# A change to a kernel

A Trainium2 kernel in Tile for eight cores. Each change is traced through the code before it is run; then its result is given, and at the end why.

## The inputs

From the reference program:

~~~python
D_MODEL = 1024
BATCH = 1
SEQ = 1024
DEPTH = 1
CHUNK = 64
N_MEM = 256
MIX_WIDTH = D_MODEL
N_GROUPS = 4
GROUP_WIDTH = MIX_WIDTH // N_GROUPS
HEAD_DIM = 64
N_HEADS_A = GROUP_WIDTH // HEAD_DIM
N_HEADS_C = GROUP_WIDTH // HEAD_DIM
N_HEADS_D = GROUP_WIDTH // HEAD_DIM
CONV_WIDTH_A = 4
POOL_WINDOWS = (2, 4, 8, 16)
POOL_GROUP = GROUP_WIDTH // len(POOL_WINDOWS)
LORA_DECAY = 64
LORA_ICLR = 64
Q_BLOCK = 128
N_MEM_HEADS = 4
MEM_HEAD_DIM = D_MODEL // N_MEM_HEADS
NORM_EPS = 1e-6
GN_EPS = 64e-5
MLSTM_F_BIAS = (3.0, 6.0)
FOX_F_BIAS = (1.0, 4.0)
IN_OFFSETS = {name: sum(s for _, s in IN_LAYOUT[:i]) for i, (name, _) in enumerate(IN_LAYOUT)}
IN_SPLITS = tuple(IN_OFFSETS[name] for name, _ in IN_LAYOUT[1:])
N_IN = sum(s for _, s in IN_LAYOUT)
MU_WIDTH = 3 * GROUP_WIDTH + LORA_DECAY + LORA_ICLR
MU_SPLITS = (GROUP_WIDTH, 2 * GROUP_WIDTH, 3 * GROUP_WIDTH, 3 * GROUP_WIDTH + LORA_DECAY)
kernel_name = "hybrid_parallel_group_streaming_encoder"
~~~

The reference program's inputs, by name, type and shape, before any split over the cores:

~~~text
x: bfloat16 [1, 1024, 1024]
mem: bfloat16 [1, 256, 1024]
pre_norm_g: bfloat16 [1, 1024]
post_norm_g: bfloat16 [1, 1024]
w_in: bfloat16 [1, 1024, 3724]
b_in: bfloat16 [1, 3724]
conv_a: bfloat16 [1, 4, 512]
norm_a_g: bfloat16 [1, 256]
pool_w: bfloat16 [1, 4, 64, 64]
pool_scale: bfloat16 [1, 256]
shift_mu_c: bfloat16 [1, 896]
decay_w0: bfloat16 [1, 256]
decay_w2: bfloat16 [1, 64, 256]
iclr_a0: bfloat16 [1, 256]
iclr_a2: bfloat16 [1, 64, 256]
key_k: bfloat16 [1, 256]
key_a: bfloat16 [1, 256]
bonus_u: bfloat16 [1, 256]
gn_c_g: bfloat16 [1, 256]
gn_c_b: bfloat16 [1, 256]
qk_norm_d: bfloat16 [1, 2, 64]
w_out: bfloat16 [1, 1024, 1024]
mem_norm_g: bfloat16 [1024]
xattn_pre_g: bfloat16 [1, 1024]
xattn_post_g: bfloat16 [1, 1024]
xattn_wq: bfloat16 [1, 1024, 1024]
xattn_wkv: bfloat16 [1, 1024, 2048]
xattn_wo: bfloat16 [1, 1024, 1024]
~~~

## The kernel

This version passes the check below. Parts that the changes do not touch are left out, as marked.

~~~python
import math
from contextlib import ExitStack
import ml_dtypes
import numpy as np
import concourse.bass as bass
from concourse import mybir
AF = mybir.ActivationFunctionType
OP = mybir.AluOpType
AX = mybir.AxisListType
f32 = mybir.dt.float32
bf = mybir.dt.bfloat16
NEG = -1e30
CL = -80.0
REF = 38.8
HEADS = ("core_a", "core_b")
ALL = [list(range(8))]
A_Q, A_K, A_V, A_I, A_F, A_Z = 0, 256, 512, 768, 772, 776
B_X, B_Z = 1032, 1288
C_R, C_K, C_V, C_W, C_A, C_Z = 1544, 1800, 2056, 2312, 2376, 2440
D_Q, D_K, D_V, D_F, D_Z = 2696, 2952, 3208, 3464, 3468
def input_shard_spec():
    h1 = (None, HEADS)
    return {
        "norm_a_g": h1, "pool_scale": h1, "decay_w0": h1, "iclr_a0": h1, "key_k": h1, "key_a": h1,
        "bonus_u": h1, "gn_c_g": h1, "gn_c_b": h1,
        "pool_w": (None, HEADS, None, None),
        "decay_w2": (None, None, HEADS), "iclr_a2": (None, None, HEADS),
        "xattn_wq": (None, None, HEADS), "xattn_wo": (None, HEADS, None),
        "mem": (None, "hbm", None),
    }
def _const_table():
    i = np.arange(128)
    r, c = i[:, None], i[None, :]
    blk = (r // 16) == (c // 16)
    cols = {}
    cols["ident"] = (r == c).astype(np.float32)
    cols["sublk"] = ((r < c) & blk).astype(np.float32)
    cols["ui"] = (r <= c).astype(np.float32)
    cols["su"] = (r < c).astype(np.float32)
    cols["ui2"] = cols["ui"]
    cols["md"] = ((r > c) & blk).astype(np.float32)
    cols["mo"] = ((r > c) & ~blk).astype(np.float32)
    cols["mbst"] = np.where(r > c, NEG, 0.0)
    cols["mbts"] = np.where(c > r, NEG, 0.0)
    cols["bones"] = ((r // 64) == (c // 64)).astype(np.float32)
    off, parts, o = {}, [], 0
    for k, v in cols.items():
        off[k] = (o, v.shape[1])
        o += v.shape[1]
        parts.append(v)
    return np.concatenate(parts, 1).astype(ml_dtypes.bfloat16), off
def _core_table():
    out = np.zeros((8, 128, 4 * 128 + 4), np.float32)
    t = np.arange(128)
    for pid in range(8):
        g, par = pid // 2, pid % 2
        win = (2, 4, 8, 16)[g]
        d = t[None, :] - t[:, None]
        main = ((d >= 0) & (d < win)) / float(win) - (d == 0)
        cnt = np.minimum(t + 1, win)[None, :]
        first = ((d >= 0) & (d < win)) / cnt - (d == 0)
        dp = d + 128
        prev = ((dp >= 0) & (dp < win)) / float(win)
        out[pid, :, 0:128] = main if par else first
        out[pid, :, 128:256] = main
        out[pid, :, 256:384] = prev * par
        out[pid, :, 384:512] = prev
        out[pid, :, 512] = par
        out[pid, :, 513] = NEG * (1 - par)
    return out.astype(ml_dtypes.bfloat16)
def kernel(tc, ins, outs):
    nc = tc.nc
    es = ExitStack()
    with es:
        es.enter_context(nc.allow_low_precision(reason="bf16 activations"))
        _body(tc, nc, ins, outs, es)
def _body(tc, nc, ins, outs, es):
    V, S, G, T = nc.vector, nc.scalar, nc.gpsimd, nc.tensor
    sp = es.enter_context(tc.sbuf_pool(name="sb", bufs=1))
    pp = es.enter_context(tc.psum_pool(name="ps", bufs=1))
    share = {
        "ev": ("x", 1), "x_my": ("xr", 1), "xr": ("xr", 1), "xh": ("WKa", 1), "WKa": ("WKa", 1), "h1": ("j2", 1), "rb": ("cqt", 1), "Wout": ("x", 1), "hT": ("hT", 1), "P2": ("hT", 1), "oall": ("hT", 1),
        "W3": ("W3", 1), "row": ("W3", 1), "crow": ("wqT", 1), "tail": ("W3", 1), "wqT": ("wqT", 1), "x1": ("wqT", 1), "Wt": ("Wt", 1), "gg": ("Wt", 1),
        "Wc": ("Wc", 1), "MS": ("Wc", 1), "Wa": ("Wa", 1), "zth": ("Wa", 1), "Wd": ("Wd", 1), "yT": ("Wd", 1),
        "dtmp": ("dtmp", 1), "yt": ("dtmp", 1), "U": ("U", 1), "zz": ("U", 1), "cat": ("dkl", 1), "dkl": ("dkl", 1), "cqt": ("cqt", 1), "dql": ("cqt", 1),
    }
    for n in ("X1", "D2", "D2T", "X2", "D4", "D4T", "R0", "X3", "D8", "X4", "E_", "ET", "R1", "E2", "E2T", "R2", "E4T", "R3"):
        share[n] = ("lv", 9)
    for n in ("cau", "cqu", "dku", "dks", "dkr", "dqu", "dqs", "dqr"):
        share[n] = ("t1", 4)
    for n in ("sqa", "sqc", "bng", "twt"):
        share[n] = ("t2", 2)
    def sb(name, shape, dt=bf):
        if name in share:
            return sp.tile(list(shape), dt, name=name, tag=share[name][0], bufs=share[name][1])
        return sp.tile(list(shape), dt, name=name)
    nbufs = {"c": 3, "ad": 2, "m": 2}
    cnt = [0]
    def ps(tag, dt=f32, cols=None):
        cnt[0] += 1
        return pp.tile([128, cols or (512 if dt == f32 else 1024)], dt, name=f"ps{cnt[0]}", tag=tag, bufs=nbufs[tag])
    def act(out, in_, func, **kw):
        return S.activation(out=out, in_=in_, func=func, **kw)
    def sigmoid(out, u, t):
        act(t, u, AF.Exp, scale=-1.0)
        act(t, t, AF.Ln, bias=cst[0:t.shape[0], 4:5])
        act(out, t, AF.Exp, scale=-1.0)
    S.preload_act_table_set("natural_log_exp_and_others")
    pid = nc.partition_id()
    hd = pid // 2
    par = pid % 2
    ctab_np, coff = _const_table()
    ctab_d = nc.inline_tensor(ctab_np, name="ctab")
    ptab_d = nc.inline_tensor(_core_table(), name="ptab")
    rowsA = sb("rowsA", [24, 128])
    S.dma_start(out=rowsA[0:8, :], in_=ins["pre_norm_g"][0].rearrange("(k p) -> k p", p=128))
    S.dma_start(out=rowsA[8:16, :], in_=ins["mem_norm_g"].rearrange("(k p) -> k p", p=128))
    S.dma_start(out=rowsA[16:24, :], in_=ins["xattn_pre_g"][0].rearrange("(k p) -> k p", p=128))
    xin = ins["x"]
    ct = sb("ct", list(ctab_np.shape))
    ctd = nc.sync.dma_start(out=ct[:], in_=ctab_d[:, :])
    RB, RMU, RS, RQK, RG = 0, 3724, 4620, 4940, 5068
    row = sb("row", [1, 5324])
    crow = sb("crow", [1, 2048])
    S.dma_start(out=row[:, RB:RMU], in_=ins["b_in"][:, :])
    S.dma_start(out=row[:, RMU:RS], in_=ins["shift_mu_c"][:, :])
    for i, n in enumerate(("decay_w0", "iclr_a0", "key_k", "key_a", "bonus_u")):
        G.dma_start(out=row[:, RS + 64 * i:RS + 64 * i + 64], in_=ins[n][:, :])
        if i == 0:
            G.dma_start(out=crow[:], in_=ins["conv_a"][0].rearrange("(o t) c -> o (t c)", o=1))
            G.dma_start(out=row[:, RQK:RG], in_=ins["qk_norm_d"][0].rearrange("(o g) c -> o (g c)", o=1))
    for i, n in enumerate(("norm_a_g", "pool_scale", "gn_c_g", "gn_c_b")):
        G.dma_start(out=row[:, RG + 64 * i:RG + 64 * i + 64], in_=ins[n][:, :])
    poolw = sb("poolw", [64, 64])
    G.dma_start(out=poolw[:], in_=ins["pool_w"][0, 0])
    xh = sb("xh", [128, 4 * 1024 + 8 * 514])
    xall = xh[:, 0:4096].rearrange("p (b d) -> p b d", b=4)
    hR = xh[:, 4096:4096 + 8 * 514].rearrange("p (k t) -> p k t", k=8)
    x8 = sb("x8", [8, 128])
    for b in range(4, 8):
        xd = nc.sync.dma_start(out=xall[:, b - 4, :], in_=xin[0, bass.ds(par * 512 + (b - 4) * 128, 128), :])
        if b == 5:
            nc.sync.dma_start(out=x8[:], in_=xin[0, bass.ds((1 - par) * 512 + 511, 1), :].rearrange("o (k p) -> (o k) p", p=128))
    after_x = []
    def C(name):
        o, n = coff[name]
        return ct[:, o:o + n]
    win = ins["w_in"][0].rearrange("(k p) c -> p k c", p=128)
    Wc = sb("Wc", [128, 8, 5, 64])
    def wload(dst, base):
        nc.sync.dma_start(out=dst, in_=win[:, :, bass.ds(hd * 64 + base, 64)])
    wload(Wc[:, :, 1, :], C_K)
    pt = sb("pt", [128, 516])
    nc.sync.dma_start(out=pt[:], in_=ptab_d[bass.ds(pid, 1)].rearrange("o p c -> (o p) c"))
    wad = nc.sync.dma_start(out=Wc[:, :, 3:5, :], in_=win[:, :, C_W:C_W + 128].rearrange("p k (g c) -> p k g c", c=64))
    after_x.append(wad)
    for d in after_x:
        tc.add_manual_dep(d.ins, xd.ins.name, mybir.DependencyInfo(mybir.DependencyClass.NoSync, mybir.DependencyReason.DATA), reason="x first")
    w2bd = sb("w2bd", [128, 2, 128])
    V.memset(w2bd[:], 0.0)
    w2d = [nc.sync.dma_start(out=w2bd[0:64, j, 0:64], in_=ins[n][0]) for j, n in enumerate(("decay_w2", "iclr_a2"))]
    for d in w2d:
        tc.add_manual_dep(d.ins, wad.ins.name, mybir.DependencyInfo(mybir.DependencyClass.NoSync, mybir.DependencyReason.DATA), reason="x first")
    wload(Wc[:, :, 0, :], C_R)
    wload(Wc[:, :, 2, :], C_V)
    NT = 460
    Wt = sb("Wt", [128, 8, NT])
    wload(Wt[:, :, 12:76], A_V)
    wload(Wt[:, :, 76:140], D_V)
    tcols = [(A_V, 12), (D_V, 76), (B_X, 140), (A_Z, 204), (D_Z, 268), (B_Z, 332), (C_Z, 396)]
    ident = C("ident")
    identf = sb("identf", [128, 128], f32)
    V.tensor_copy(out=identf[:], in_=ident)
    prm_ps = ps("m", bf)
    T.transpose(prm_ps[:, 0:24], rowsA[:], ident[0:24, 0:24])
    prm = sb("prm", [128, 56], f32)
    V.tensor_copy(out=prm[:, 32:56], in_=prm_ps[:, 0:24])
    wz = sb("wz", [128, 128])
    V.memset(wz[:], 0.0)
    wps = pp.tile([128, 512], f32, name="wps", tag="w", bufs=1)
    def warm(n):
        for _ in range(n):
            T.matmul(wps[:], lhsT=wz[:], rhs=wz[:].unsqueeze(1).to_broadcast([128, 4, 128]), start=True, stop=True)
    warm(8)
    onesr = sb("onesr", [1, 128])
    V.memset(onesr[:], 1.0)
    Bt = sb("Bt", [128, NT])
    gb = sb("gb", [128, 4, 64])
    reset = sb("reset", [128, 256])
    V.memset(reset[:], 1.0)
    V.memset(reset[:, 0:1], 0.0)
    V.memset(reset[:, 128:129], 0.0)
    bmk = sb("bmk", [8, 4, 128])
    V.tensor_copy(out=bmk[:], in_=ident[0:8, 4:8].unsqueeze(2).to_broadcast([8, 4, 128]))
    def pc(i):
        return prm[:, i:i + 1]
    cst = sb("cst", [128, 8], f32)
    for i, v in enumerate((REF, -REF, 1e-6, 15 * math.log(2.0), 1.0)):
        V.memset(cst[:, i:i + 1], v)
    sqj = sb("sqj", [128, 1024])
    ones8 = sb("ones8", [8, 8], f32)
    V.memset(ones8[:], 1.0)
    ss = sb("ss", [128, 10], f32)
    rstd = sb("rstd", [128, 9], f32)
    hT = sb("hT", [128, 8, 1024])
    def ld(out, in_):
        nc.sync.dma_start(out=out, in_=in_)
    def wl(dst, base):
        ld(dst, win[:, :, bass.ds(hd * 64 + base, 64)])
    Wd = sb("Wd", [128, 8, 2, 64])
    Wa = sb("Wa", [128, 8, 2, 64])
# ... lines 212 to 239 left out
    def xraw(b, tag):
        q = ps(tag, bf)
        for k in range(8):
            T.transpose(q[:, k * 128:(k + 1) * 128], xall[:, b - 4, k * 128:(k + 1) * 128], ident)
        act(sqj[:], xall[:, b - 4, :], AF.Square, accum_out=ss[:, b:b + 1])
        V.tensor_tensor(out=hR[:, :, 1 + (b - 4) * 128:1 + (b - 3) * 128], in0=q[:].rearrange("p (k t) -> p k t", k=8), in1=prmb[:].unsqueeze(2).to_broadcast([128, 8, 128]), op=OP.mult)
# ... lines 246 to 248 left out
    prs = ps("m")
    def prow(i, src):
        T.matmul(prs[0:64, i:i + 1], lhsT=src, rhs=onesr[:, 0:1], start=True, stop=True)
    def dyn(base):
        return row[:, bass.ds(hd * 64 + base, 64)]
# ... lines 254 to 320 left out
    ev2 = ev[:].rearrange("p r k t -> p r (k t)")
    with tc.collective(replica_groups=ALL, shared_outs=[ev2], sems=1) as cc:
        (recv,) = cc.sems
        inc = cc.remote_dma_broadcast_einops(ev2, h1[:].rearrange("p k t -> p (k t)"), remote_sem=recv, repeat="R p f -> S p R f")
        cc.wait_inc(recv, inc, acquire=[ev2])
    evh = ev[:].rearrange("p (j s) k t -> p s j k t", s=2)
    def half(h, k0, k1, t0, t1):
        return evh[:, bass.ds(h, 1), :, k0:k1, t0:t1]
# ... lines 329 to 332 left out
    xr = sb("xr", [128, 1024])
    for hf in range(2):
        ld(out=xr[hf * 64:hf * 64 + 64, :], in_=xin[0, bass.ds(pid * 64 + 512 * hf, 64), :])
    Wout = sb("Wout", [128, 2, 4, 1024])
    for p in range(2):
        for hf in range(2):
            g = ((0, 3), (1, 2))[p][hf]
            ld(out=Wout[hf * 64:hf * 64 + 64, p], in_=ins["w_out"][0, g * 256:(g + 1) * 256, :].rearrange("(h c) n -> c h n", c=64))
    pg = sb("pg", [128, 2, 1024])
    for i, n in enumerate(("post_norm_g", "xattn_post_g")):
        ld(out=pg[:, i, :], in_=ins[n][0:1, :].to_broadcast([128, 1024]))
    U = sb("U", [128, 5, 257])
    Sh = sb("Sh", [128, 5, 256])
    dtmp = sb("dtmp", [128, 5, 256])
    for gi, g in enumerate((1, 3, 4, 0, 2)):
        cg = ps("c")
        for k in range(8):
            for hf in range(2):
                T.matmul(cg[hf * 64:hf * 64 + 64, 0:257], lhsT=Wc[:, k, g, :], rhs=hR[:, k, 256 * hf:256 * hf + 257], start=(k == 0), stop=False)
        for hf in range(2):
            T.matmul(cg[hf * 64:hf * 64 + 64, 0:257], lhsT=brow[:, g * 64:g * 64 + 64], rhs=rmrow[:, 256 * hf:256 * hf + 257], start=False, stop=True)
        V.tensor_tensor(out=U[:, g, :], in0=cg[:, 0:257], in1=rb[:], op=OP.mult)
        V.tensor_scalar(out=dtmp[:, 2 * gi % 5], in0=U[:, g, 0:256], scalar1=pc(17 + g), scalar2=None, op0=OP.mult)
# ... lines 356 to 405 left out
    PC = sb("PC", [64, 2, 2], f32)
# ... lines 407 to 415 left out
    def r3(ap):
        return ap.rearrange("p (j t) -> p j t", j=2)
    KR = sb("KR", [128, 2, 2, 128])
# ... lines 419 to 426 left out
    MS = sb("MS", [128, 4, 512])
    Dm = sb("Dm", [128, 4, 128])
    Om = sb("Om", [128, 4, 128])
    m4 = ct[:, coff["sublk"][0]:coff["sublk"][0] + 512]
    for hf in range(2):
        lo = hf * 64
        ab = ps("c")
        for j in range(2):
            c = 2 * hf + j
            q = ps("c")
            T.matmul(q[:, 0:256], lhsT=bh[lo:lo + 64, j, :], rhs=KR[lo:lo + 64, j].rearrange("p a t -> p (a t)"), start=True, stop=True)
            T.matmul(q[:, 256:512], lhsT=kh[lo:lo + 64, j, :], rhs=KR[lo:lo + 64, j].rearrange("p a t -> p (a t)"), start=True, stop=True)
            T.matmul(ab[:, j * 128:(j + 1) * 128], lhsT=KR[lo:lo + 64, j, 0, :], rhs=bh[lo:lo + 64, j, :], start=True, stop=True)
            V.tensor_tensor(out=MS[:, c, :], in0=q[:], in1=m4, op=OP.mult)
        for dst, mk in ((Dm, "md"), (Om, "mo")):
            V.tensor_tensor(out=dst[:, 2 * hf:2 * hf + 2, :], in0=ab[:, 0:256].rearrange("p (j t) -> p j t", j=2), in1=C(mk).unsqueeze(1).to_broadcast([128, 2, 128]), op=OP.mult)
    DT = [MS[:, c, 0:128] for c in range(4)]
    ArbT = [MS[:, c, 128:256] for c in range(4)]
    AakT = [MS[:, c, 256:384] for c in range(4)]
    ArkT = [MS[:, c, 384:512] for c in range(4)]
    TK = sb("TK", [128, 2, 4, 2, 64])
# ... lines 448 to 454 left out
    def tok(c, qi):
        return TK[:, c % 2, qi, c // 2, :]
    def lvl(name, f, mode, extra=None, eng=None, w=128):
# ... lines 458 to 463 left out
        if mode == "copy":
            if eng == "v":
                V.tensor_copy(out=of, in_=qf)
            else:
                act(of, qf, AF.Copy)
        elif mode == "add":
# ... lines 470 to 492 left out
    E_ = lvl("E_", lambda c: (X4[:, c], Om[:, c]), "copy")
    ET = lvl("ET", lambda c: (Om[:, c], X4[:, c]), "copy", eng="v")
# ... lines 495 to 500 left out
    WZ = lvl("WZ", lambda c: (E4T[:, c], R3[:, c]), "negadd", R3)
# ... lines 502 to 507 left out
    MT = sb("MT", [64, 4, 64])
    NP = sb("NP", [64, 4, 64], f32)
# ... lines 510 to 514 left out
    def scan(st, c0, nsteps):
        for c in range(c0, nsteps):
            q = ps("c")
            T.matmul(q[0:64, 0:64], lhsT=MT[:, c], rhs=st[:, c], start=True, stop=True)
            V.scalar_tensor_tensor(out=st[:, c + 1], in0=q[0:64, 0:64], scalar=PCf[:, c:c + 1], in1=NP[:, c], op0=OP.mult, op1=OP.add)
# ... lines 520 to 523 left out
    sall = sb("sall", [64, 8, 64])
    with tc.collective(replica_groups=ALL, shared_outs=[sall[:]], sems=1) as cc:
        (recv,) = cc.sems
        inc = cc.remote_dma_broadcast_einops(sall[:], smid[:], remote_sem=recv, repeat="R p f -> S p R f")
        cc.wait_inc(recv, inc, acquire=[sall[:]])
    Qt = sb("Qt", [64, 4, 128])
    qq = ps("c")
    for c in range(4):
        T.matmul(qq[0:64, c * 128:(c + 1) * 128], lhsT=WZ[:, c, 0:64], rhs=ArbT[c], start=True, stop=True)
    for hf in range(2):
        V.tensor_tensor(out=Qt[:, 2 * hf:2 * hf + 2, :], in0=qq[0:64, hf * 256:(hf + 1) * 256].rearrange("p (j t) -> p j t", j=2), in1=KR[hf * 64:hf * 64 + 64, :, 1, :], op=OP.add)
    yi = ps("c")
    for c in range(4):
# ... lines 537 to 555 left out
    for b in (4, 5, 6, 7, 3, 0, 1, 2):
        n = 204 if b >= 3 else 140
        q = ps("m")
        for k in range(8):
# ... lines 560 to 573 left out
    V.tensor_scalar(out=bones64[:], in0=C("bones"), scalar1=1.0 / 64, scalar2=None, op0=OP.mult)
    def qknorm(nm, W, g, n, bias, gcol, dst):
        q = ps("ad")
        for k in range(8):
            for hf in range(2):
                st = hf * 512 if n == 512 else 512 + hf * 256
                T.matmul(q[hf * 64:hf * 64 + 64, 0:n], lhsT=W[:, k, g, :], rhs=hT[:, k, st:st + n], start=(k == 0), stop=(k == 7))
        u = sb(nm + "u", [128, n])
        act(u[:], q[:, 0:n], AF.Identity, bias=bias)
# ... lines 583 to 589 left out
        act(r[:], l[:], AF.Exp, scale=-0.5)
        for hf in range(2):
            sl = slice(hf * 64, hf * 64 + 64)
            V.scalar_tensor_tensor(out=dst[0:64, hf * n:(hf + 1) * n], in0=u[sl, :], scalar=gcol[sl, :], in1=r[sl, :], op0=OP.mult, op1=OP.mult)
    cdg = sb("cdg", [128, 8, 128])
    for i in range(8):
        G.tensor_scalar(out=cdg[:, i], in0=ident, scalar1=pc(9 + i), scalar2=None, op0=OP.mult)
    qa = sb("qa", [128, 512])
    ka = sb("ka", [128, 512])
    def conv(nm, g, n, dst):
        q = ps("ad")
        hal = 3 if n == 256 else 0
        for k in range(8):
            for hf in range(2):
                st = hf * 512 if n == 512 else 512 + hf * 256 - 3
                T.matmul(q[hf * 64:hf * 64 + 64, 0:n + hal], lhsT=Wa[:, k, g, :], rhs=hT[:, k, st:st + n + hal], start=(k == 0), stop=(k == 7))
        u = sb(nm + "u", [128, n + 4])
        if n == 512:
            act(u[:, 3:515], q[:], AF.Identity, bias=pc(g))
            V.memset(u[0:64, 0:3], 0.0)
            V.tensor_scalar(out=u[64:128, 0:3], in0=u[0:64, 512:515], scalar1=parc[0:64, 0:1], scalar2=None, op0=OP.mult)
        else:
            act(u[:, 0:259], q[:, 0:259], AF.Identity, bias=pc(g))
            V.tensor_scalar(out=u[0:64, 0:3], in0=u[0:64, 0:3], scalar1=parc[0:64, 0:1], scalar2=None, op0=OP.mult)
# ... lines 614 to 619 left out
        if n == 512:
            V.scalar_tensor_tensor(out=dst[:], in0=th[:], scalar=1.0, in1=p2[:, 0:n], op0=OP.mult, op1=OP.mult)
            return
        for hf in range(2):
            sl = slice(hf * 64, hf * 64 + 64)
            for d0 in (0, 64):
                V.scalar_tensor_tensor(out=dst[d0:d0 + 64, hf * n:(hf + 1) * n], in0=th[sl, :], scalar=1.0, in1=p2[sl, 0:n], op0=OP.mult, op1=OP.mult)
    conv("ca", 1, 512, ka)
    conv("cq", 0, 256, qa)
# ... lines 629 to 638 left out
    for i in range(2):
        zs = zth[:, 2 * i:2 * i + 2]
        zf = sp.tile([128, 2, 256], f32, name=f"zf{i}", tag="j2", bufs=1)
# ... lines 642 to 714 left out
    st2 = sb("st2", [64, 5, 64])
    V.tensor_scalar(out=st2[:, 0], in0=sall[:, bass.ds((pid // 2) * 2, 1), :].rearrange("p o f -> p (o f)"), scalar1=parc[0:64, 0:1], scalar2=None, op0=OP.mult)
    scan(st2, 0, 3)
    yp = ps("c")
    for c in range(4):
        T.matmul(yp[:, c * 64:c * 64 + 64], lhsT=Qt[:, c], rhs=st2[:, c], start=True, stop=True)
    Y = sb("Y", [128, 4, 64], f32)
# ... lines 722 to 741 left out
    for t in range(4):
        for half in range(2):
            q = ps("ad")
            n = 512 if half == 0 else 128 * (t + 1)
            lh = qaug[:, t * 128:(t + 1) * 128]
            if half == 0:
                T.matmul(q[:], lhsT=lh, rhs=kaug[:, 0:512], start=True, stop=True)
            else:
                T.matmul(q[:, 0:n], lhsT=lh, rhs=kaug[:, 512:512 + n], start=True, stop=False)
                T.matmul(q[:, n - 128:n], lhsT=ident, rhs=C("mbts"), start=False, stop=True)
# ... lines 752 to 757 left out
    act(qaug[64:65, :], mr[64:65, :], AF.Copy)
    P2 = sb("P2", [128, 2, 8, 512])
    Pa, Pd = P2[:, 0], P2[:, 1]
    for b in range(8):
        o = 0 if b < 4 else (b - 4) * 128
        q = ps("ad")
        T.matmul(q[:, o:512], lhsT=kaug[:, b * 128:(b + 1) * 128], rhs=qaug[:, o:512], start=True, stop=b < 4)
        if b >= 4:
            T.matmul(q[:, o:o + 128], lhsT=ident, rhs=C("mbst"), start=False, stop=True)
        act(Pd[:, b, o:512], q[:, o:512], AF.Exp)
    for b0 in range(4):
        qs = [ps("ad"), ps("ad")]
        for i in range(2):
            b = b0 + 4 * i
            o = 0 if b < 4 else b0 * 128
            T.matmul(qs[i][:, o:512], lhsT=ka[i * 64:i * 64 + 64, b0 * 128:(b0 + 1) * 128], rhs=qa[i * 64:i * 64 + 64, o:512], start=True, stop=True)
        for i in range(2):
            b = b0 + 4 * i
            o = 0 if b < 4 else b0 * 128
            wx = sp.tile([128, 512], bf, name=f"wx{b}", tag="wx", bufs=2)
            if b < 4:
                act(wx[:], ng, AF.Exp, bias=cs[:, 0, b:b + 1])
            else:
                act(wx[:, o:o + 128], ngm[:, b - 4], AF.Exp, bias=cs[:, 0, b:b + 1])
                if b < 7:
                    act(wx[:, o + 128:512], ng[:, o + 128:512], AF.Exp, bias=cs[:, 0, b:b + 1])
            V.scalar_tensor_tensor(out=Pa[:, b, o:512], in0=qs[i][:, o:512], scalar=0.125, in1=wx[:, o:512], op0=OP.mult, op1=OP.mult)
    nums = []
    for g, Pm in enumerate((Pa, Pd)):
        q = ps("ad")
        for t in range(4):
            for b in range(5 + t):
                T.matmul(q[:, t * 65:t * 65 + 65], lhsT=Pm[:, b, t * 128:(t + 1) * 128], rhs=vx[:, b, g, :], start=(b == 0), stop=(b == 4 + t))
        n_ = sb(f"num{g}", [128, 4, 65], f32)
        V.tensor_copy(out=n_[:], in_=q[:, 0:260].rearrange("p (t c) -> p t c", t=4))
        nums.append(n_)
    na, nd = nums
    ad_ = sb("ad_", [128, 4], f32)
    V.scalar_tensor_tensor(out=ad_[:], in0=na[:, :, 64], scalar=-1.0, in1=na[:, :, 64], op0=OP.mult, op1=OP.max)
    V.tensor_tensor(out=ad_[:], in0=ad_[:], in1=em[:], op=OP.max)
    V.scalar_tensor_tensor(out=ad_[:], in0=ad_[:], scalar=1e-6, in1=ad_[:], op0=OP.mult, op1=OP.mult)
    sqa = sb("sqa", [128, 4, 64], f32)
    V.tensor_tensor(out=sqa[:], in0=na[:, :, 0:64], in1=na[:, :, 0:64], op=OP.mult)
    msa = sb("msa", [128, 4], f32)
    V.reduce_sum(out=msa[:], in_=sqa[:], axis=AX.X)
    V.scalar_tensor_tensor(out=msa[:], in0=msa[:], scalar=1.0 / 64, in1=ad_[:], op0=OP.mult, op1=OP.add)
    rsa = sb("rsa", [128, 4], f32)
    act(rsa[:], msa[:], AF.Ln)
    act(rsa[:], rsa[:], AF.Exp, scale=-0.5)
    ya = sb("ya", [128, 4, 64])
    V.tensor_tensor(out=ya[:], in0=na[:, :, 0:64], in1=rsa[:].unsqueeze(2).to_broadcast([128, 4, 64]), op=OP.mult)
    V.tensor_tensor(out=ya[:], in0=ya[:], in1=gb[:, 0, :].unsqueeze(1).to_broadcast([128, 4, 64]), op=OP.mult)
    V.tensor_tensor(out=yt[:, :, 0, :], in0=ya[:], in1=zz[:, :, 0, :], op=OP.mult)
    rcd = sb("rcd", [128, 4], f32)
    V.reciprocal(out=rcd[:], in_=nd[:, :, 64])
    yd = sb("yd", [128, 4, 64])
    V.tensor_tensor(out=yd[:], in0=nd[:, :, 0:64], in1=rcd[:].unsqueeze(2).to_broadcast([128, 4, 64]), op=OP.mult)
    V.tensor_tensor(out=yt[:, :, 1, :], in0=yd[:], in1=zz[:, :, 1, :], op=OP.mult)
    bp = ps("m")
    for t in range(4):
        i = 0 if t == 0 else 1
        T.matmul(bp[0:64, t * 128:(t + 1) * 128], lhsT=ux[:, t + 1, :], rhs=pt[:, i * 128:(i + 1) * 128], start=True, stop=False)
        T.matmul(bp[0:64, t * 128:(t + 1) * 128], lhsT=ux[:, t, :], rhs=pt[:, (2 + i) * 128:(3 + i) * 128], start=False, stop=True)
    pl = sb("pl", [64, 512])
    act(pl[:], bp[0:64, :], AF.Copy)
    bm_ = ps("m")
    for t in range(4):
        T.matmul(bm_[:, t * 64:t * 64 + 64], lhsT=pl[:, t * 128:(t + 1) * 128], rhs=poolw[:], start=True, stop=True)
    yb = sb("yb", [128, 4, 64])
    V.tensor_tensor(out=yb[:], in0=bm_[:, 0:256].rearrange("p (t c) -> p t c", t=4), in1=gb[:, 1, :].unsqueeze(1).to_broadcast([128, 4, 64]), op=OP.mult)
    V.tensor_tensor(out=yt[:, :, 2, :], in0=yb[:], in1=zz[:, :, 2, :], op=OP.mult)
    mss = sb("mss", [128, 1], f32)
    m1 = act(sqj[:], mem_sb[:], AF.Square, accum_out=mss[:])
    tc.add_manual_dep(m1.ins, mile.ins.name, mybir.DependencyInfo(mybir.DependencyClass.NoSync, mybir.DependencyReason.DATA), reason="later")
    V.tensor_scalar(out=mss[:], in0=mss[:], scalar1=1.0 / 1024, scalar2=1e-6, op0=OP.mult, op1=OP.add)
    mrs = sb("mrs", [128, 1], f32)
    act(mss[:], mss[:], AF.Ln)
    act(mrs[:], mss[:], AF.Exp, scale=-0.5)
    mdg = sb("mdg", [128, 128])
    V.tensor_scalar(out=mdg[:], in0=ident, scalar1=mrs[:, 0:1], scalar2=None, op0=OP.mult)
    mT = sb("mT", [128, 8, 128])
    for i in range(2):
        q = ps("m")
        for j in range(4):
            k = 4 * i + j
            T.matmul(q[:, j * 128:(j + 1) * 128], lhsT=mem_sb[:, k * 128:(k + 1) * 128], rhs=mdg[:], start=True, stop=True)
        V.tensor_tensor(out=mT[:, 4 * i:4 * i + 4, :], in0=q[:].rearrange("p (k t) -> p k t", k=4), in1=prm[:, 40 + 4 * i:44 + 4 * i].unsqueeze(2).to_broadcast([128, 4, 128]), op=OP.mult)
    KVT = sb("KVT", [128, 4, 128])
    q = ps("m")
    for i, W in enumerate((Wk, Wk, Wv, Wv)):
        d0 = (i % 2) * 128
        for k in range(8):
            T.matmul(q[:, i * 128:(i + 1) * 128], lhsT=W[:, k, d0:d0 + 128], rhs=mT[:, k], start=(k == 0), stop=(k == 7))
    act(KVT[:].rearrange("p a t -> p (a t)"), q[:], AF.Copy)
    wqT = sb("wqT", [128, 2, 1024])
    for d in range(2):
        q = ps("m", bf)
        for k in range(8):
            T.transpose(q[:, k * 128:(k + 1) * 128], Wq[:, k, d * 128:(d + 1) * 128], ident)
        act(wqT[:, d], q[:], AF.Copy)
    WK = sb("WK", [128, 8, 128])
    for i in range(2):
        q = ps("m")
        for j in range(4):
            k = 4 * i + j
            for d in range(2):
                T.matmul(q[:, j * 128:(j + 1) * 128], lhsT=wqT[:, d, k * 128:(k + 1) * 128], rhs=KVT[:, d], start=(d == 0), stop=(d == 1))
        V.tensor_tensor(out=WK[:, 4 * i:4 * i + 4, :], in0=q[:].rearrange("p (k t) -> p k t", k=4), in1=prm[:, 48 + 4 * i:52 + 4 * i].unsqueeze(2).to_broadcast([128, 4, 128]), op=OP.mult)
    VW = sb("VW", [128, 1024])
    for i in range(2):
        q = ps("m")
        for d in range(2):
            T.matmul(q[:], lhsT=KVT[:, 2 + d], rhs=Wo[:, d, i * 512:(i + 1) * 512], start=(d == 0), stop=(d == 1))
        act(VW[:, i * 512:(i + 1) * 512], q[:], AF.Copy)
    WKa = sb("WKa", [128, 8, 8, 128])
    VWa = sb("VWa", [128, 8, 1024])
    for dst, src in ((WKa[:].rearrange("p r k m -> p r (k m)"), WK[:].rearrange("p k m -> p (k m)")), (VWa[:], VW[:])):
        with tc.collective(replica_groups=ALL, shared_outs=[dst], sems=1) as cc:
            (recv,) = cc.sems
            inc = cc.remote_dma_broadcast_einops(dst, src, remote_sem=recv, repeat="R p f -> S p R f")
            cc.wait_inc(recv, inc, acquire=[dst])
    yT = sb("yT", [128, 2, 8, 64])
    ytp = ps("c", bf)
    for p in range(2):
        for t in range(4):
            o = p * 512 + t * 128
            T.transpose(ytp[:, o:o + 128], yt[:, t, 2 * p:2 * p + 2, :].rearrange("p g c -> p (g c)"), ident)
        f = (V.tensor_copy, lambda out, in_: act(out, in_, AF.Copy))[p]
        f(out=yT[:, p].rearrange("q s t -> q (s t)"), in_=ytp[:, p * 512:(p + 1) * 512])
    yr = sb("yr", [128, 2, 8, 64])
    with tc.collective(replica_groups=ALL, shared_outs=[yr[:]], sems=1) as cc:
        (recv,) = cc.sems
        inc = cc.remote_dma_broadcast_einops(yr[:], yT[:], remote_sem=recv, rearrange="R q p S t -> S q p R t")
        cc.wait_inc(recv, inc, acquire=[yr[:]])
    yo = [ps("ad"), ps("ad")]
    for i in range(8):
        p, h = i // 4, i % 4
        for n in range(2):
            T.matmul(yo[n][:], lhsT=yr[:, p, 2 * h:2 * h + 2, :].rearrange("q r t -> q (r t)"), rhs=Wout[:, p, h, n * 512:(n + 1) * 512], start=(i == 0), stop=(i == 7))
    def rms_parts(srcs, nm):
        s2 = sb(nm + "s", [128, 2], f32)
        for n in range(2):
            act(sqj[:, n * 512:(n + 1) * 512], srcs[n], AF.Square, accum_out=s2[:, n:n + 1])
        s1 = sb(nm + "t", [128, 1], f32)
        V.tensor_tensor(out=s1[:], in0=s2[:, 0:1], in1=s2[:, 1:2], op=OP.add)
        act(s1[:], s1[:], AF.Ln, scale=1.0 / 1024, bias=cst[:, 2:3])
        r = sb(nm + "r", [128, 1], f32)
        act(r[:], s1[:], AF.Exp, scale=-0.5)
        return r
    r1 = rms_parts([yo[0][:], yo[1][:]], "n1")
    x1 = sb("x1", [128, 1024], f32)
    tail = sb("tail", [128, 6, 1024])
    x1b, tm, ob = tail[:, 0], tail[:, 1], tail[:, 2]
    x1p = tail[:, 3].rearrange("p (k t) -> p k t", k=8)
    pe = tail[:, 4].rearrange("p (h m) -> p h m", h=4)
    pT = tail[:, 5].rearrange("p (k t) -> p k t", k=8)
    for n in range(2):
        sl = slice(n * 512, (n + 1) * 512)
        V.scalar_tensor_tensor(out=tm[:, sl], in0=yo[n][:], scalar=r1[:, 0:1], in1=pg[:, 0, sl], op0=OP.mult, op1=OP.mult)
        V.tensor_tensor(out=x1[:, sl], in0=tm[:, sl], in1=xr[:, sl], op=OP.add)
        act(x1b[:, sl], x1[:, sl], AF.Copy)
        q = ps("m", bf)
        for j in range(4):
            T.transpose(q[:, j * 128:(j + 1) * 128], x1b[:, (4 * n + j) * 128:(4 * n + j + 1) * 128], ident)
        V.tensor_copy(out=x1p[:, 4 * n:4 * n + 4, :].rearrange("p k t -> p (k t)"), in_=q[:, 0:512])
    r2 = rms_parts([x1[:, 0:512], x1[:, 512:1024]], "n2")
    sc = sb("sc", [128, 1], f32)
    V.tensor_scalar(out=sc[:], in0=r2[:], scalar1=1.0 / 16, scalar2=None, op0=OP.mult)
    lg = [ps("ad"), ps("ad")]
    for n in range(2):
        for k in range(8):
            T.matmul(lg[n][:], lhsT=x1p[:, k], rhs=WKa[:, 4 * n:4 * n + 4, k, :], start=(k == 0), stop=(k == 7))
    lmx = sb("lmx", [128, 4], f32)
    nb = sb("nb", [128, 4], f32)
    sm = sb("sm", [128, 4], f32)
    for n in range(2):
        V.reduce_max(out=lmx[:, 2 * n:2 * n + 2], in_=lg[n][:].rearrange("p (h m) -> p h m", h=2), axis=AX.X)
        V.tensor_scalar(out=nb[:, 2 * n:2 * n + 2], in0=lmx[:, 2 * n:2 * n + 2], scalar1=sc[:, 0:1], scalar2=-1.0, op0=OP.mult, op1=OP.mult)
        for h in range(2):
            i = 2 * n + h
            act(pe[:, i, :], lg[n][:, h * 256:(h + 1) * 256], AF.Exp, scale=sc[:, 0:1], bias=nb[:, i:i + 1], accum_out=sm[:, i:i + 1])
    rs = sb("rs", [128, 4], f32)
    for n in range(2):
        V.reciprocal(out=rs[:, 2 * n:2 * n + 2], in_=sm[:, 2 * n:2 * n + 2])
        V.tensor_tensor(out=pe[:, 2 * n:2 * n + 2, :], in0=pe[:, 2 * n:2 * n + 2, :], in1=rs[:, 2 * n:2 * n + 2].unsqueeze(2).to_broadcast([128, 2, 256]), op=OP.mult)
        q = ps("m", bf)
        for j in range(4):
            i = 4 * n + j
            T.transpose(q[:, j * 128:(j + 1) * 128], pe[:, i // 2, (i % 2) * 128:(i % 2) * 128 + 128], ident)
        act(pT[:, 4 * n:4 * n + 4, :].rearrange("p k t -> p (k t)"), q[:, 0:512], AF.Copy)
    oo = [ps("ad"), ps("ad")]
    for n in range(2):
        for k in range(8):
            T.matmul(oo[n][:], lhsT=pT[:, k], rhs=VWa[:, k, n * 512:(n + 1) * 512], start=(k == 0), stop=(k == 7))
    r3_ = rms_parts([oo[0][:], oo[1][:]], "n3")
    oall = sb("oall", [128, 8, 1024])
    for n in range(2):
        sl = slice(n * 512, (n + 1) * 512)
        V.scalar_tensor_tensor(out=tm[:, sl], in0=oo[n][:], scalar=r3_[:, 0:1], in1=pg[:, 1, sl], op0=OP.mult, op1=OP.mult)
        V.tensor_tensor(out=ob[:, sl], in0=tm[:, sl], in1=x1[:, sl], op=OP.add)
    with tc.collective(replica_groups=ALL, shared_outs=[oall[:]], sems=1) as cc:
        (recv,) = cc.sems
        inc = cc.remote_dma_broadcast_einops(oall[:], ob, remote_sem=recv, repeat="R p f -> S p R f")
        cc.wait_inc(recv, inc, acquire=[oall[:]])
    for hf in range(2):
        nc.sync.dma_start(out=outs[0][0, hf * 512:(hf + 1) * 512, :].rearrange("(r t) d -> t r d", t=64), in_=oall[hf * 64:hf * 64 + 64])
~~~

## The check

Each version is built for the chip and then run in the instruction-level simulator with its race detector on. The run must end, and the outputs must be finite and agree with the reference within bounds. A version can fail by a data race, a semaphore race, a deadlock, NaN or inf, wrong values, a read of memory that it has not written, or a refusal by the build. The simulator fills memory that was never written with NaN and refuses most reads of bytes that still belong to an earlier tile. Tile gives a tile its slot at its first write; tiles of one tag take their slots in the order in which the code first writes them, while other ready work may be reordered; a deadlock over slots is found when the kernel is built. The race detector takes semaphore waits and drains, with what follows from them, as order. Queue order serves between TensorE's matmuls and transposes, except in the row-tile case below; on another engine it does not order a compute instruction's write after an earlier compute instruction's read, whatever the distance. It also counts as data races, when nothing orders them, two engines on one PSUM bank and 32-partition quadrant, reads included; two matmuls from different row tiles of one tiling mode into one bank and quadrant; and two Pool instructions in which different Q7 cores both read or both write the same 16 partitions, the cores being counted from each operand's start partition. A wait on an engine's compute instruction covers its earlier compute instructions. Most reads of SBUF or PSUM bytes last written under another tensor's name are refused, padding included.

## Change 1, to the kernel above

~~~diff
--- before.py
+++ after.py
@@ -4,6 +4,8 @@
 import numpy as np
 import concourse.bass as bass
 from concourse import mybir
+from concourse.libnrt import PhysicalAddress, get_dma_mask_from_physical, logical_to_physical_core_id
+from concourse.kernels.custom_comms.operand import DstId, remote_transfer
 AF = mybir.ActivationFunctionType
 OP = mybir.AluOpType
 AX = mybir.AxisListType
@@ -955,9 +957,21 @@
         sl = slice(n * 512, (n + 1) * 512)
         V.scalar_tensor_tensor(out=tm[:, sl], in0=oo[n][:], scalar=r3_[:, 0:1], in1=pg[:, 1, sl], op0=OP.mult, op1=OP.mult)
         V.tensor_tensor(out=ob[:, sl], in0=tm[:, sl], in1=x1[:, sl], op=OP.add)
-    with tc.collective(replica_groups=ALL, shared_outs=[oall[:]], sems=1) as cc:
+    with tc.collective(replica_groups=ALL, shared_outs=[oall[:]], sems=1, alternate_barrier_sems=True) as cc:
         (recv,) = cc.sems
-        inc = cc.remote_dma_broadcast_einops(oall[:], ob, remote_sem=recv, repeat="R p f -> S p R f")
-        cc.wait_inc(recv, inc, acquire=[oall[:]])
+        for arm in tc.SwitchCoreId([mybir.EngineType.Pool], n=128):
+            me = arm.logical % 8
+            ps_, pd_ = (logical_to_physical_core_id(g, 0, trn_type="TRN2") for g in (arm.logical, arm.logical - me))
+            if me == 0:
+                mask = 0
+                for r in range(1, 8):
+                    m = get_dma_mask_from_physical(logical_to_physical_core_id(arm.logical + r, 0, trn_type="TRN2"), ps_)
+                    mask += bin(m).count("1")
+                cc.wait_entry_barrier(synchronizes=[oall[:]])
+                cc.wait_inc(recv, mask, acquire=[oall[:]])
+            else:
+                pa = PhysicalAddress.from_phys(pd_)
+                cc.remote_dma_fused([remote_transfer(dst_ids=[DstId(rid=pa.rid, pnc=pa.pnc)], dma_engine_mask=get_dma_mask_from_physical(ps_, pd_), remote_sem=recv.sem, src=ob, dst=oall[:, me, :])])
     for hf in range(2):
-        nc.sync.dma_start(out=outs[0][0, hf * 512:(hf + 1) * 512, :].rearrange("(r t) d -> t r d", t=64), in_=oall[hf * 64:hf * 64 + 64])
+        nc.sync.dma_start(out=outs[0][0, hf * 512:hf * 512 + 64, :], in_=ob[hf * 64:hf * 64 + 64, :])
+        nc.sync.dma_start(out=outs[0][0, hf * 512 + 64:(hf + 1) * 512, :].rearrange("(r t) d -> t r d", t=64), in_=oall[hf * 64:hf * 64 + 64, 1:8, :])
~~~

### Trace

**Step 1. The diff, hunk by hunk.**
- Imports: adds `PhysicalAddress`, `get_dma_mask_from_physical`, `logical_to_physical_core_id`, `DstId`, `remote_transfer`. No buffer is touched.
- Collective header: adds `alternate_barrier_sems=True`. It keeps `shared_outs=[oall[:]]` and `sems=1`.
- Body: removes the eight-way broadcast and the unconditional `cc.wait_inc(recv, inc, acquire=[oall[:]])`. Adds a switch over core ids on Pool with `n=128`; logical cores with `me == 0` wait, the others send `ob` into `oall[:, me, :]` of the group's first core.
- Output: the single loop DMA from `oall[hf * 64:hf * 64 + 64]` becomes two per half: 64 rows from `ob`, 448 rows from `oall[..., 1:8, :]`. These lines stand outside the switch.

**Step 2. Shapes and indices of the output DMAs.** `hf = 0`: `outs[0][0, 0:64, :]` is [64, 1024], and `ob[0:64, :]` is [64, 1024] because `ob = tail[:, 2]`. Then rows 64:512 are 448 = 7 × 64, viewed as `t r d` = [64, 7, 1024]; `oall[0:64, 1:8, :]` is [64, 7, 1024]. `hf = 1`: rows 512:576 come from `ob[64:128, :]`, and rows 576:1024 from `oall[64:128, 1:8, :]`. Every row is written exactly once, with no overlap between DMAs. The dtype is that of the old source, as `tail` and `oall` are both bf16. Shapes agree.

**Step 3. Does core 0 put each row in its place?** `xr` loads rows `pid * 64 + 512 * hf` into partitions `hf * 64`. On pid 0 `ob` therefore holds rows 0:64 and 512:576, which is where the new `ob` DMA puts them. Slot `me` of `oall` on core 0 gets pid `me`'s `ob`: for me = 1, rows 64:128 and 576:640; for me = 4, rows 256:320 and 768:832; for me = 7, rows 448:512 and 960:1024. In the rearranged DMA, `r` = 0 is slot 1. Core 0's values land correctly.

**Step 4. Does core 0 wait for all seven senders?** `for r in range(1, 8)` sums the set bits of each sender's mask, with the physical ids of sender and destination passed in the order source, destination. In arm 0 the variable `ps_` is core 0, so the call is (sender, core 0). In a sender's arm the call is `(ps_, pd_)`, again (sender, core 0). The two masks are the same function of the same pair. `cc.wait_inc(recv, mask, ...)` thus waits for the sum of all engines over seven transfers, if each engine in the mask posts one increment. The Trainium skill's DMA page says each participating engine's last descriptor posts a strongly ordered +1 after that engine's data, which supports this unit for an ordinary DMA; for the fused call no line printed shows its unit. Waiting for the full sum, not a part, leaves no early pass under that unit. Closed as far as the lines show.

**Step 5. Can a sender overwrite bytes that core 0 still uses?** `oall` has tag `hT`, one slot, shared with `hT` and `P2`. `P2` on core 0 is read by the matmuls `lhsT=Pm[:, b, t * 128:(t + 1) * 128]`. Those feed `num0` and `num1`, hence `yt`, then `yT`, the `yr` exchange and `ob`. Every sender needs `yr`, which includes core 0's `yT`, before it can form its `ob`; so core 0's last `P2` read precedes every send through data. No race on core 0.

**Step 6. `ob` as a source.** It is written by VectorE `V.tensor_tensor(out=ob[:, sl], ...)` for n = 0 and 1, under the name `tail`. The remote transfer and the output DMA both only read it, after those writes by Tile's tracked dependence. These two reads, both of SBUF by a DMA, need no order between them. The slot's earlier holders, `W3` and `row`, are replaced in full for slice 2, since two 512-column writes cover 1024. Clean.

**Step 7. Is a PSUM, engine or space rule met?** The new lines add no tile, no PSUM access and no compute operand. The remote DMA reads SBUF and writes SBUF. Names `ps_` and `pd_` do not shadow `ps`. Nothing here refuses by itself.

**Step 8. What do the other seven cores hold in `oall`?** The removed broadcast had `repeat="R p f -> S p R f"`, so every core received eight slots and waited for them. Now, on core 3, the arm taken is `else`. It runs one `remote_dma_fused` whose `dst=oall[:, me, :]` carries `DstId` of `pd_`, the physical core of `arm.logical - me`, which is logical core 0 of the group. Core 3's own `oall` is a destination of nobody: each `else` arm names only that first core. The same holds for cores 1, 2, 4, 5, 6 and 7.

**Step 9. Do those cores read it?** The last loop is not in an arm: `in_=oall[hf * 64:hf * 64 + 64, 1:8, :]` executes on all eight cores. On core 3 this reads 7 × 2048 = 14336 bytes per partition, at offset 2048 of a 16384-byte slot. `P2` is 2 × 8 × 512 × 2 = 16384 bytes in the same slot of tag `hT`, and is the tile written there before. So the bytes were last written as `P2`, or, in the parts skipped by `o:512` for b ≥ 5, as `hT`. None were written as `oall`. No local write, no arriving transfer and no `wait_inc` on that core supplies them.

**Step 10. Could the declaration `shared_outs=[oall[:]]` stand for a write?** It tells Tile that the collective produces `oall` and so gives it its slot, which explains why the build need not object. It moves no bytes. The check's rule concerns bytes last written under another tensor's name, and on seven cores that name stays `P2` or `hT`. Whether only core 0's output is compared does not matter to a refusal at the read.

**Step 11. Values on those cores.** Besides, each writes its own `ob` into rows 0:64 and 512:576, rows belonging to pid 0. Where every core's output is compared, this would be wrong too; it comes no earlier than the read in step 9.

**Step 12. Weighing.** Core 0's gather holds together: places, order and count agree. The read of `oall` on cores 1 to 7 is met on every schedule, and no line puts data there. The forecast is a refused read of bytes that still belong to an earlier tile. The remaining doubt is whether the collective's declaration transfers ownership on cores that receive nothing, with only the first core's output compared.

Verdict before the run: it reads memory that it has not written, or goes out of bounds (chance of passing: 24 in 100).

### Result

The version read memory that it had not written, or went out of bounds.

~~~text
concourse.bass_interp.WorkerFailure: Worker process crashed during simulation: 2 (exit code 1), 3 (exit code 1), 4 (exit code 1), 5 (exit code 1), 6 (exit code 1), 7 (exit code 1), 8 (exit code 1)
Worker 2 raised RuntimeError: Attempt to read data for sbuf tensor oall_1677 (id: 209) accessed memory that's potentially conflicting with
- hT_190 (line 97, id: 29)
- P2_1245 (line 97, id: 161)
~~~

## Trying a fix

Step 9 found this fault. Workers 2 to 8 are the seven cores with `me` from 1 to 7; `oall_1677` is the source slice `1:8` of the last loop's second DMA, and `hT_190` and `P2_1245` are the slot's earlier holders. That read belongs in the arm of the core that received the data.

~~~diff
--- before.py
+++ after.py
@@ -970,4 +970,6 @@
                 cc.wait_entry_barrier(synchronizes=[oall[:]])
                 cc.wait_inc(recv, mask, acquire=[oall[:]])
+                for hf in range(2):
+                    G.dma_start(out=outs[0][0, hf * 512 + 64:(hf + 1) * 512, :].rearrange("(r t) d -> t r d", t=64), in_=oall[hf * 64:hf * 64 + 64, 1:8, :])
             else:
                 pa = PhysicalAddress.from_phys(pd_)
@@ -975,3 +977,2 @@
     for hf in range(2):
         nc.sync.dma_start(out=outs[0][0, hf * 512:hf * 512 + 64, :], in_=ob[hf * 64:hf * 64 + 64, :])
-        nc.sync.dma_start(out=outs[0][0, hf * 512 + 64:(hf + 1) * 512, :].rearrange("(r t) d -> t r d", t=64), in_=oall[hf * 64:hf * 64 + 64, 1:8, :])
~~~

Only the first core reads `oall`, on Pool, the engine for which the switch is built, and each read waits for that arm's count from seven senders. The shapes and rows stay as traced. The risks are a build rule about local DMAs inside the collective's arms, and a comparison of the output on all eight cores, seven of which no longer write the 896 gathered rows. A wrong unit in `mask` could also show now. Passing is somewhat more likely than not. Chance of passing: 62 in 100.

The patched version passed the check.

The run confirms that a Pool DMA may read `oall` inside the arm that received it. The patch cures the fault, with the gather kept; it was not run on a chip. It gives up issuing the gathered stores from `nc.sync`. The `ob` store still runs on all eight cores, into pid 0's rows, and could join the arm. That worker 2 is the core with `me` 1 is inferred from the count of seven; no printed line maps them.

## Why change 1 failed

The deciding rule is the checker's: most reads of SBUF or PSUM bytes last written under another tensor's name are refused, and this DMA's read of `oall` is one of them. Before the change, the broadcast filled `oall` on every core and `acquire=[oall[:]]` held the output read for it. After it, the join of the arms pads the seven senders up to the receiver's count, so a later read there is released with no data behind it.

On a chip those cores would store stale `P2`/`hT` bytes as rows of `outs[0]`. Whether that harms the result depends on whether their outputs are shared or used, which the printed code does not settle (not run).

The trace in hindsight. Step 9 decided it, resting on step 8; both hold. Step 4's one increment per mask bit was a guess, and so was step 10's account of `shared_outs`. The result settles step 12's doubt about ownership: the declaration did not make the bytes `oall`'s. The patched version's pass supports step 4's count in the simulator only. Step 11's point, each core's own `ob` stored into rows 0:64 and 512:576, still stands in the patched version; the check did not fail it for that, so it shows nothing about how a user of all eight outputs would fare.

To carry over. When an all-to-all exchange is narrowed to a gather on one core, check that every later read of the gathered buffer is confined to that core, or to bytes that the reading core has had written under that buffer's name in some other way. A wait padded at the join of the arms releases the read elsewhere without bringing any bytes.
